# A change to a kernel

A Trainium2 kernel in Tile. Each change is traced through the code before it is run; then its result is given, and at the end why.

## The inputs

From the reference program:

~~~python
D_MODEL = 1024
BATCH = 1
SEQ = 256
DEPTH = 2
GRID_W = 64
CTX_LEN = 256
N_MIXERS = 3
HEAD_DIM = 64
ROPE_BASE = 10000.0
ROPE_PAIRS_PER_AXIS = HEAD_DIM // 4
Q_BLOCK = 128
NORM_EPS = 1e-6
NEG_INF = -1e30
DIFF_HEADS = D_MODEL // (2 * HEAD_DIM)
NA_HEADS = D_MODEL // HEAD_DIM
NA_KH_MAX = 8
NA_KW = 16
SWA_HEADS = D_MODEL // HEAD_DIM
SWA_KV_HEADS = SWA_HEADS // 4
SWA_WINDOW = 128
D_FF = 2816
CONV_W = 3
N_LAYERS_A = (DEPTH + N_MIXERS - 1) // N_MIXERS
N_LAYERS_B = (DEPTH + N_MIXERS - 2) // N_MIXERS
N_LAYERS_C = (DEPTH + N_MIXERS - 3) // N_MIXERS
N_BRANCH = 4
BRANCH_WIDTH = D_MODEL // N_BRANCH
NSA_HEADS = BRANCH_WIDTH // HEAD_DIM
NSA_CMP_LEN = 32
NSA_CMP_STRIDE = 16
NSA_CMP_HIDDEN = 2 * HEAD_DIM
NSA_SEL_LEN = 64
NSA_N_SEL = 16
NSA_WINDOW = 512
NSA_FORCE_BONUS = 1.0e4
POOL_WINDOWS = (2, 4, 8, 16)
POOL_GROUP = BRANCH_WIDTH // len(POOL_WINDOWS)
CONV_WIDTH = 3
FOX_HEADS = BRANCH_WIDTH // HEAD_DIM
ROPE_THETA = 500000.0
ROPE_DIM = HEAD_DIM // 4
def setup_inputs(seed=0):
    out = dict(first_inputs(seed))
    for name, value in second_inputs(seed + 1).items():
        if name != "x":
            out[name + "_2"] = value
    return out
def setup_inputs(seed=0):
    import zlib
    import numpy as np
    out = dict(_drawn_inputs(seed))
    spreads = {}
    factors = {'cmp_pos_2': 4.752, 'cmp_b1_2': 23.454, 'cmp_b2_2': 8.0}
    for name, (base, spread) in spreads.items():
        noise = np.random.default_rng([zlib.crc32(name.encode()), seed]).standard_normal(out[name].shape)
        drawn = base * np.exp(spread * noise) if base else spread * noise
        out[name] = __import__('jax').numpy.asarray(drawn.astype(out[name].dtype))
    for name, factor in factors.items():
        out[name] = (out[name] * factor).astype(out[name].dtype)
    return out
~~~

## The kernel

This version passes the check below. Parts that the changes do not touch are left out, as marked.

~~~python
import math
from contextlib import ExitStack
import numpy as np
import concourse.bass as bass
import concourse.tile as tile
from concourse import mybir
F32 = mybir.dt.float32
F32R = mybir.dt.float32r
AF = mybir.ActivationFunctionType
ALU = mybir.AluOpType
AX = mybir.AxisListType
PS = bass.MemoryType.PSUM
P = 128
D = 1024
KC = 8
T = 256
# ... lines 17 to 25 left out
ADAV = [(0, 5, k) for k in range(KC)] + [(1, v, k) for v in (0, 1, 2, 3, 4, 5) for k in range(KC)]
def _chunks(w, order):
    k, n = w.shape
    v = w.reshape(k // P, P, n // P, P).transpose(2, 1, 0, 3)
    return v[np.asarray(order)]
def _pairs(w, order):
    v = _chunks(w, order)
    n = v.shape[0]
    return v.reshape(n // 2, 2, P, -1).transpose(0, 2, 1, 3).reshape(n // 2, P, -1)
def _cols(v):
    v = np.asarray(v)
    v = v.reshape(v.shape[:-1] + (v.shape[-1] // P, P))
    return np.moveaxis(v, -1, 0)
class Pack:
    def __init__(self):
        self.off, self.parts, self.n = {}, [], 0
    def add(self, name, a):
        a = np.asarray(a, dtype=np.float32)
        a = a.reshape(P, -1)
        self.off[name] = (self.n, self.n + a.shape[1])
        self.parts.append(a)
        self.n += a.shape[1]
# ... lines 48 to 162 left out
def _layout_second(a, i):
    t1, wvs, mg, wb, wo, w1, w2, pw = [], [], [], [], [], [], [], []
    for l in range(DEPTH):
        w = i["w_in_2"][l]
        kc, vc, ks, vs, kw, vw = (w[:, 256 + 64 * j : 320 + 64 * j] for j in range(6))
        q, g, po, cv = w[:, 0:256], w[:, 640:652], w[:, 652:908], w[:, 908:1676]
        fq, fk, fv = w[:, 1676:1932], w[:, 1932:2188], w[:, 2188:2444]
        f, ga, me = w[:, 2444:2448][:, HORD], w[:, 2448:3472], w[:, 3472:]
        g = np.concatenate([g[:, 4 * j : 4 * j + 4][:, HORD] for j in range(3)], axis=1)
        tw = np.concatenate([kc, vc, ks, kw, kw, ks, q, fq, fk, po, cv, ga], axis=1)
        t1.append(_chunks(tw, range(tw.shape[1] // P)).reshape(-1, P, KC * P))
        vv = np.concatenate([vs, vw, fv, g, f], axis=1)
        wvs.append(vv.reshape(2, 4, P, 400).transpose(0, 2, 1, 3).reshape(2, P, 1600))
        mc = _chunks(me, range(32)).reshape(4, 8, P, KC * P)
        mg.append(mc.transpose(1, 2, 0, 3).reshape(8, P, 4, KC * P))
        b = i["w_branch_2"][l].reshape(4, 2, P, 8, P)
        wb.append(b.transpose(3, 2, 0, 1, 4).reshape(8, P, 1024))
        wo.append(_pairs(i["w_out_2"][l], range(8)))
        c1 = i["cmp_w1_2"][l].reshape(2, 32, 64, P)
        w1.append(c1.transpose(0, 2, 1, 3).reshape(P, 2, 2048).transpose(1, 0, 2))
        c2 = i["cmp_w2_2"][l]
        w2.append(np.concatenate([c2[0], c2[0], c2[1]], axis=1))
# ... lines 185 to 188 left out
        pw.append(z.transpose(1, 0, 2).reshape(P, 256))
    a["t1"], a["wvs"], a["mg"], a["wbr"] = np.stack(t1), np.stack(wvs), np.stack(mg), np.stack(wb)
    a["wo2"], a["cw1"] = np.stack(wo), np.stack(w1)
    a["cw2pw"] = np.concatenate([np.stack(w2), np.stack(pw)], axis=2)
class K:
# ... lines 194 to 197 left out
    def nm(self, s):
        self.uid += 1
        return f"{s}_{self.uid}"
    def pool(self, name, bufs=1, space=None):
# ... lines 202 to 204 left out
    def t(self, pool, shape, tag, dt=F32, bufs=None):
        kw = {} if bufs is None else {"bufs": bufs}
        return pool.tile(shape, dt, tag=tag, name=self.nm(tag), **kw)
# ... lines 208 to 212 left out
        self.ps = ctx.enter_context(self.pool("ps", space=PS))
# ... lines 214 to 223 left out
        nc.vector.memset(self.cs, 0.0)
        nc.scalar.activation(self.cs[:, :, 0:2], cc, AF.Silu)
        self.ada = [self.t(self.per, [P, 6, KC, 2], f"ada{l}") for l in range(DEPTH)]
        self.nA = [[self.t(self.per, [P, KC, 2], f"nA{l}{w}") for w in range(2)] for l in range(DEPTH)]
    def C(self, name):
        if name in self.co:
            a, b = self.co[name]
            return self.cst[:, a:b]
        a, b = self.co2[name]
        return self.cst2[:, a:b]
    def V(self, name):
        a, b = self.vo[name]
        return self.vec[:, a:b]
# ... lines 237 to 249 stand in the diff
        ps = self.sb()
        for _ in range(n):
            self.nc.tensor.matmul(ps[:, 0:T], z[:, 0:P], z, start=True, stop=True)
    def split(self, raw, n):
        nc = self.nc
        hi = self.t(self.st, [P, 1024], "whi", F32R, bufs=self.wb)
        lo = self.t(self.st, [P, 1024], "wlo", F32R, bufs=self.wb)
        nc.scalar.activation(hi[:, :n], raw, AF.Copy)
        self.nsplit += 1
        eng = nc.gpsimd if self.pool_every and self.nsplit % self.pool_every == 0 else nc.vector
        eng.tensor_tensor(lo[:, :n], raw, hi[:, :n].bitcast(F32), op=ALU.subtract)
        return hi, lo
    nsplit, pool_every = 0, 0
    wb = 4
    def wload(self, src, units):
# ... lines 265 to 268 left out
        for u in units:
            out.append(self.split(raw[:, o : o + u], u))
            o += u
        return out
    def mm3(self, ps, w, wsl, x, start, stop):
# ... lines 274 to 276 left out
        if self.plan or self.pin:
            self.tc.keep_in_program_order(first)
        nc.tensor.matmul(ps, wh, x[1], start=False, stop=False)
        nc.tensor.matmul(ps, wl, x[0], start=False, stop=stop)
# ... lines 281 to 288 left out
    def step(self):
        self.plan.pop(0)[1]()
# ... lines 291 to 295 left out
    def hilo(self, hi, lo, src, scale=None):
        nc = self.nc
        nc.scalar.activation(hi, src, AF.Copy)
        nc.vector.tensor_tensor(lo, src, hi.bitcast(F32), op=ALU.subtract)
    def ada_load(self, p, raw=None):
        if raw is None:
            raw = self.t(self.st, [P, 2048], "raw", bufs=3)
        self.nc.sync.dma_start(raw, self.i["ada"][p])
        return raw
    def ada_piece(self, p, raw=None):
        self.ada_columns(p, *self.ada_parts(p, raw))
    def ada_parts(self, p, raw=None):
        nc = self.nc
# ... lines 309 to 315 stand in the diff
                    ps[32 * j : 32 * j + 32, 0:256],
                    self.cs[:, 4 * r + j, :],
                    raw[:, 4 * r + j, :],
                    start=(r == 0),
                    stop=(r == 1),
                    tile_position=(0, 32 * j),
                )
# ... lines 323 to 328 stand in the diff
            nc.tensor.transpose(ps[:, 256 + P * v : 256 + P * v + P], part[:, v * P : (v + 1) * P], self.ident)
        (v0, k0), (v1, k1) = PIECES[p]
        ab = self.V("adab").rearrange("p (l v k) -> p l v k", l=DEPTH, v=6)[:, 0, v0 : v1 + 1, k0 : k1 + 1]
        dst = self.ada[0][:, v0 : v1 + 1, k0 : k1 + 1, :].rearrange("p v k c -> p (v k) c") if v0 == v1 else self.ada[0][:, v0 : v1 + 1, k0, :]
        ab = ab.rearrange("p v k -> p (v k)").rearrange("p (a o) -> p a o", o=1)
        col = self.t(self.nrm, [P, 2, 2], "acol", bufs=2)
        nc.vector.tensor_reduce(
            col, ps[:, 256:512].rearrange("p (v j i) -> p v i j", v=2, j=4)[:, :, 0:2, :], axis=AX.X, op=ALU.add
        )
        nc.vector.tensor_tensor(dst, col, ab.to_broadcast([P, 2, 2]), op=ALU.add)
        for v, k in PIECES[p]:
            self.ada_gain(0, v, k)
    def ada_gain(self, l, v, k):
# ... lines 342 to 347 left out
    def ada_steps(self, pool, n, after):
# ... lines 349 to 357 left out
        for _ in range(n):
# ... lines 359 to 373 left out
    def ada_vector(self, g):
        nc = self.nc
        l, v, _ = ADAV[g * KC]
# ... lines 377 to 391 left out
    def norm_add(self, s, x, gain=1.0):
        nc = self.nc
        if s["k"] == 0:
            s["acc"] = self.t(self.nrm, [P, T], "nacc" + s["tag"], bufs=1)
            nc.scalar.activation(s["acc"], x, AF.Square, scale=gain)
        else:
# ... lines 398 to 400 left out
            eng.tensor_tensor(s["acc"], s["acc"], sq, op=ALU.add)
        s["k"] += 1
    def norm_pairs(self, s, x, pool, pin=False):
        nc = self.nc
        for k in range(KC // 2):
            sq = self.t(pool, [P, 512], "p", bufs=4).rearrange("p (e t) -> p e t", e=2)
            first = nc.scalar.activation(sq, x[:, 2 * k : 2 * k + 2, :], AF.Square)
            if pin and k == 0:
                self.tc.keep_in_program_order(first)
# ... lines 410 to 413 left out
    def keep(self, ins):
        if self.ordered:
            self.tc.keep_in_program_order(ins)
    ordered = False
    def norm_mean(self, s):
        nc = self.nc
        ps = self.misc()
        ones = self.C("onesD")
        for t in range(2):
            o = ps[:, 2 * t : 2 * t + 2]
            parts = [s["pair"][:, e, :] for e in range(2)] if "pair" in s else [s["acc"]]
# ... lines 425 to 436 left out
    def norm_bcast(self, rstd):
        nc = self.nc
        ps = self.misc((P, T))
# ... lines 440 to 468 left out
        nc = self.nc
        z = self.t(pool, [P, 2, KC, T + 2], "v", F32R)
        self.fz = z[:, 0], z[:, 1]
        b = self.ada[l][:, 3, :, :]
        nc.scalar.activation(z[:, 0, :, T : T + 2], b, AF.Copy)
        nc.vector.tensor_tensor(z[:, 1, :, T : T + 2], b, z[:, 0, :, T : T + 2].bitcast(F32), op=ALU.subtract)
    def scale_fz(self, l, m):
        nc = self.nc
        x, a = self.xT[:, m, 0:T], self.nA[l][1][:, m, 0:1]
        hi, lo = self.fz[0][:, m, 0:T], self.fz[1][:, m, 0:T]
        nc.scalar.activation(hi, x, AF.Copy, scale=a)
        nc.vector.scalar_tensor_tensor(lo, x, a, hi.bitcast(F32), op0=ALU.mult, op1=ALU.subtract)
    def up_z(self, l, j, accs=None):
# ... lines 482 to 488 stand in the diff
    def up_z_late(self, l, js, late):
# ... lines 490 to 496 stand in the diff
        for ws, pss in res:
            for which in range(2):
                self.proj(pss[which], ws[which], self.fz[0], self.fz[1], T + 2, kcs=range(KC - late, KC))
        return res
    def ffn(self, l, halves, h_hi, h_lo, sts, mid=None, pre=(), bc=None):
        nc, i = self.nc, self.i
        n = T * len(halves)
        cw = self.V("fcw").rearrange("p (l t c) -> p l t c", l=DEPTH, t=3)
        cb = self.V("fcb").rearrange("p (l c) -> p l c", l=DEPTH)
        with self.pool(f"ffn{l}") as fp:
            def up(j, jj, ghi, glo, ws=None, groups=(halves,), pz=None):
                if ws is None:
                    ws = self.wload(i["up"][l, j], [1024, 1024])
                for gr in groups:
                    ns = len(gr)
                    m = T * ns
                    cols = slice(T * gr[0], T * gr[0] + m)
                    us = []
                    for which in range(2):
                        c = which * NF + j
                        if pz:
                            ps = self.t(self.nrm, [P, T], "nt", bufs=5)
                            shift = self.t(self.nrm, [P, 2], "nvar", bufs=2)
                            nc.vector.tensor_copy(shift, pz[which][:, T : T + 2])
# ... lines 521 to 527 stand in the diff
                        pv = ps.rearrange("p (s t) -> p s t", s=ns)
                        uv = u.rearrange("p (s t) -> p s t", s=ns)
                        nc.vector.scalar_tensor_tensor(
                            uv[:, :, 1:T], pv[:, :, 0 : T - 1], cw[:, l, 0, c : c + 1], uv[:, :, 1:T],
                            op0=ALU.mult, op1=ALU.add,
                        )
                        nc.vector.scalar_tensor_tensor(
                            uv[:, :, 0 : T - 1], pv[:, :, 1:T], cw[:, l, 2, c : c + 1], uv[:, :, 0 : T - 1],
                            op0=ALU.mult, op1=ALU.add,
                        )
                        us.append(u)
                    nc.scalar.activation(us[1], us[1], AF.Silu)
                    nc.gpsimd.tensor_tensor(us[0], us[0], us[1], op=ALU.mult)
                    self.hilo(ghi[:, jj, cols], glo[:, jj, cols], us[0])
                return us[0][:, 0:1]
# ... lines 543 to 549 stand in the diff
                    self.mm3(ps, w, slice(o * P, o * P + P), (ghi[:, kc, c], glo[:, kc, c]), kc == 0, kc == NFH - 1)
                for q, h in enumerate(gr):
                    c = slice(T * h, T * h + T)
                    nc.vector.scalar_tensor_tensor(
                        self.xT[:, m, c], ps[:, T * q : T * q + T], self.ada[l][:, 5, m, h : h + 1], self.xT[:, m, c],
                        op0=ALU.mult, op1=ALU.add,
                    )
                    if s == 1:
                        if l == 0:
                            self.norm_add(sts[h], self.xT[:, m, c])
                        else:
                            self.first_res(m)
            for s in range(2):
                ghi = self.t(fp, [P, NFH, n], "ghi", F32R)
                glo = self.t(fp, [P, NFH, n], "glo", F32R)
                first = 0
                if s == 0:
                    first = len(pre)
                    for j, (ws, pz) in enumerate(pre):
                        up(j, j, ghi, glo, ws, [(0,)], pz)
                    if len(halves) == 2:
                        held = [p[0] for p in pre]
                        for j in range(first, 2):
                            held.append(self.wload(i["up"][l, j], [1024, 1024]))
# ... lines 574 to 584 left out
                for m in range(8):
# ... lines 586 to 590 left out
                    if s == 1 and m >= 6 and len(halves) == 2:
                        late.append((ws, m))
# ... lines 593 to 608 left out
    def chain(self, n, l, w, h, st, hh, done=None):
        r = []
        def mean():
            self.ordered = True
            r.append(self.norm_rstd(st))
            self.ordered = False
        def rest():
# ... lines 616 to 620 left out
            if done is not None:
                done.append(bc)
        self.plan = [[n[0], mean], [n[1], rest]]
    def layer0(self):
        nc, i = self.nc, self.i
        with ExitStack() as cx:
# ... lines 627 to 647 left out
            ada_in(2)
            self.warm(14)
            hhi, hlo = self.new_h()
            v = self.t(hp, [P, 4128], "v")[:, 0:4096].rearrange("p (t e) -> p t e", t=4)
            def vacc(vps, kc, w, o, between=None):
                for e, (a, b) in enumerate(((0, 0), (0, 1), (1, 0))):
                    for (tt, hf), ps in vps.items():
                        c = slice(tt * P, tt * P + P)
                        f = slice(o + 512 * hf, o + 512 * hf + 512)
                        nc.tensor.matmul(
                            ps, (hhi, hlo)[a][:, kc, c], w[b][:, f], start=(kc == 0 and e == 0), stop=(kc == KC - 1 and e == 2)
                        )
                    if between and e == 0:
                        between()
# ... lines 662 to 668 stand in the diff
                self.norm_pairs(sts[0], self.xT[:, :, 0:T], hp)
                rstd = self.norm_rstd(sts[0])
                parts = self.ada_parts(0, ada[0])
                bcs[0] = self.norm_bcast(rstd)
                self.ada_columns(0, *parts)
                for kc in range(2):
                    hi = self.t(self.st, [P, 1024], "whi", F32R, bufs=self.wb)
                    lo = self.t(self.st, [P, 1024], "wlo", F32R, bufs=self.wb)
                    ws.append((hi, lo))
                    nc.scalar.activation(hi, avs[kc], AF.Copy)
                    tmp = self.t(self.nrm, [P, T], "nt", bufs=5)
                    A, B = self.nA[0][0][:, kc, 0:1], self.ada[0][:, 0, kc, 0:1]
                    h = hhi[:, kc, 0:T], hlo[:, kc, 0:T]
                    nc.vector.scalar_tensor_tensor(tmp, self.xT[:, kc, 0:T], A, bcs[0], op0=ALU.mult, op1=ALU.mult)
# ... lines 683 to 688 left out
            for kc in range(1, KC):
# ... lines 690 to 693 left out
                if kc > 1:
                    ws.append(self.split(avs[kc], 1024))
# ... lines 696 to 700 left out
                for j in (0, 1) if kc == 1 else (kc,):
# ... lines 702 to 706 left out
                    vacc({k: a for k, a in vps.items() if k[0] >= 2}, j, ws[j], 0)
            vout(vps)
# ... lines 709 to 725 left out
            fill = list(range(KC, len(PIECES)))
            def proj(h):
                ws = self.wload(i["aqk"][h], [1024, 1024])
                res = []
                for which in range(2):
                    ps = self.acc()
                    self.proj(ps, ws[which], hhi, hlo, 512)
                    raw = self.xT[:, which, :]
                    nc.scalar.activation(raw, ps, AF.Copy)
                    self.rope1(hp, raw[:, 0:256], rope)
                    res.append(self.scaled_split(hp, raw, "qk"[which], 512, 0.125 if which == 0 else 1.0))
# ... lines 737 to 739 left out
            vps = {(2, 0): self.sb(), (3, 0): self.sb()}
            for kc in range(KC):
                if kc % 4 == 0:
                    ws = self.wload(i["av1"][kc // 4], [1024, 1024])
                vacc(vps, kc, ws[kc % 4 // 2], 512 * (kc % 2))
            vout(vps, 1)
            def wo(half, m, gr, acc):
                k = T * len(gr)
                ps = acc((P, k))
                w, o = wos[half, m // 4][m % 4 // 2], 512 * (m % 2)
                for e in range(4):
                    c = slice(T * gr[0], T * gr[0] + k)
                    x = (ohi[:, 4 * half + e, c], olo[:, 4 * half + e, c])
                    self.mm3(ps, w, slice(o + e * P, o + e * P + P), x, e == 0, e == 3)
                for q, h in enumerate(gr):
                    c = slice(T * h, T * h + T)
                    nc.vector.scalar_tensor_tensor(
                        self.xT[:, m, c], ps[:, T * q : T * q + T], self.ada[0][:, 2, m, h : h + 1], self.xT[:, m, c],
                        op0=ALU.mult, op1=ALU.add,
                    )
                    if half:
                        self.norm_add(sts[h], self.xT[:, m, c])
                        if h == 0:
                            self.scale_fz(0, m)
# ... lines 764 to 769 stand in the diff
                if h < 7:
                    nxt = proj(h + 1)
                for _ in range((2,2,2,2,1,1,1,1)[h]):
                    self.ada_piece(fill.pop(0))
                if h == 6:
                    for hf in range(2):
                        c = slice(T * hf, T * hf + T)
                        nc.sync.dma_start(self.xT[:, 0:2, c], i["xin"][hf, :, 0:2, :])
                    wo_load(0, 1)
                    for m in (4, 5):
                        wo(0, m, (0, 1), self.acc)
                if h == 7:
                    for m in (6, 7):
                        wo(0, m, (0, 1), self.acc)
                    wo_load(0, 0)
                    for m in (2, 3, 0, 1):
                        wo(0, m, (0, 1), self.acc)
            self.pool_every = 0
            sts = [self.norm_new("xc"[h]) for h in range(2)]
            late = []
            self.new_fz(hp, 0)
            for u in range(2):
# ... lines 792 to 807 stand in the diff
        if self.stop == "l0a":
            return None
        st3 = [self.norm_new("xc"[h]) for h in range(2)]
        self.pool_every = 0
        nxt = []
        def mid(h):
            if not nxt:
                nxt.extend(self.new_h())
            if h == 0:
                self.chain((7, 5), 1, 0, 0, st3[0], nxt)
            else:
                self.chain((6, 3), 1, 0, 1, st3[1], nxt)
        self.ffn(0, (0, 1), hh[0], hh[1], st3, mid, pre, bc)
        self.pool_every = 2
        return nxt
    def proj_v(self, w_in, hhi, hlo, v):
        nc = self.nc
        for hf in range(2):
            ws = {}
            def part(tts):
                vps = {tt: self.acc() if tt < 2 else self.sb() for tt in tts}
                for kc in range(KC):
# ... lines 830 to 833 left out
                    for tt in tts:
                        c = slice(tt * P, tt * P + P)
                        self.mm3r(
                            vps[tt], (hhi[:, kc, c], hlo[:, kc, c]), (w[0][:, o : o + 512], w[1][:, o : o + 512]),
                            kc == 0, kc == KC - 1,
                        )
                for tt in tts:
                    nc.scalar.activation(v[:, tt, hf * 512 : hf * 512 + 512], vps[tt], AF.Copy)
# ... lines 842 to 847 left out
    def proj(self, ps, w, hhi, hlo, n, n0=0, kcs=range(KC)):
# ... lines 849 to 853 left out
    def layer1(self, hh):
        nc, i = self.nc, self.i
        with ExitStack() as cx:
# ... lines 857 to 862 left out
            def qk(h):
                ws = self.wload(i["bqk"][h], [1024, 1024])
                ps = self.acc((P, 256))
                self.proj(ps, ws[0], hhi, hlo, 256)
                q = self.scaled_split(hp, ps, "q", 256, 0.125)
                ps = self.acc()
                self.proj(ps, ws[1], hhi, hlo, 512)
                return q, self.scaled_split(hp, ps, "k", 512, 1.0)
            self.pool_every = 3
            nxt = qk(0)
            for h in range(8):
                q, k = nxt
                self.na_pair(hp, h, q, k, v, ohi, olo)
                if h < 7:
                    nxt = qk(h + 1)
            self.pool_every = 2
            st2 = self.norm_new("x")
            self.new_fz(hp, 1)
            for m2 in range(4):
# ... lines 882 to 888 stand in the diff
                    )
                    self.norm_add(st2, self.xT[:, m, 0:256])
                    self.scale_fz(1, m)
            hhi, hlo = self.new_h()
# ... lines 893 to 899 stand in the diff
            return None
        self.fst = [self.norm_new("x"), self.norm_new("c")]
        self.ffn(1, (0,), hhi, hlo, None, None, pre, bc)
    def na_pair(self, hp, h, q, k, v, ohi, olo):
        nc = self.nc
        bias = self.t(hp, [P, 2, 2, 256], "nab", bufs=2)
        nc.sync.dma_start(bias, self.i["nab"][h].rearrange("p (j b t) -> p j b t", j=2, b=2))
        pT = self.t(hp, [P, 2, 4, 256], "pT", bufs=2)
        for b in range(2):
            sps = self.scores(q, k, slice(b * P, b * P + P), slice(0, 512))
            for j in range(2):
                sp = sps[j]
                nc.vector.tensor_tensor(sp[:, 0:256], sp[:, 0:256], bias[:, j, b, :], op=ALU.add)
                nm = self.t(hp, [P, 4], "nm", bufs=4)
                nc.vector.tensor_reduce(nm[:, 0:1], sp, axis=AX.X, op=ALU.max, negate=True)
                p = self.t(hp, [P, 512], "p", bufs=4)
                nc.scalar.activation(p, sp, AF.Exp, bias=nm[:, 0:1], accum_out=nm[:, 1:2])
                nc.vector.reciprocal(nm[:, 2:3], nm[:, 1:2])
                nc.gpsimd.tensor_scalar(p, p, nm[:, 2:3], 0.0, op0=ALU.mult, op1=ALU.add)
                tp = self.misc()
# ... lines 920 to 922 left out
        o = self.misc((P, 256))
# ... lines 924 to 947 left out
    def mm3r(self, ps, x, w, start, stop):
        nc = self.nc
        first = nc.tensor.matmul(ps, x[0], w[0], start=start, stop=False)
        if self.plan or self.pin:
            self.tc.keep_in_program_order(first)
        nc.tensor.matmul(ps, x[0], w[1], start=False, stop=False)
        nc.tensor.matmul(ps, x[1], w[0], start=False, stop=stop)
        self.tick()
    def scaled_split(self, pool, src, tag, n, scale):
        nc = self.nc
        hi = self.t(pool, [P, n], tag + "hi", F32R, bufs=2)
        lo = self.t(pool, [P, n], tag + "lo", F32R, bufs=2)
        nc.scalar.activation(hi, src, AF.Copy, scale=scale)
        if scale == 1.0:
            nc.vector.tensor_tensor(lo, src, hi.bitcast(F32), op=ALU.subtract)
        else:
            nc.vector.scalar_tensor_tensor(lo, src, scale, hi.bitcast(F32), op0=ALU.mult, op1=ALU.subtract)
        return hi, lo
    def scores(self, q, k, qs, ks):
        sps = [self.sb() for _ in range(2)]
        n = ks.stop - ks.start
# ... lines 969 to 975 stand in the diff
        sw = self.t(pool, [P, 256], "sw", bufs=1)
        nc.vector.stream_shuffle(sw, x, [(j + 16) % 32 for j in range(32)])
        nc.gpsimd.tensor_tensor(sw, sw, tab[:, 1, :], op=ALU.mult)
        nc.vector.tensor_tensor(x, x, tab[:, 0, :], op=ALU.mult)
        nc.vector.tensor_tensor(x, x, sw, op=ALU.add)
    def diff_head(self, hp, h, q, k, v, nlam, ohi, olo):
        nc = self.nc
        o_ps = self.misc((P, 4, P))
        for g in range(2):
            nk = 512 if g == 0 else 256
            kt0 = 0 if g == 0 else 2
            nkt = nk // P
            aT = self.t(hp, [P, nkt, 256], f"aT{g}", bufs=1)
            for b in range(2):
# ... lines 990 to 992 left out
                sps = self.scores(q, k, slice(qt * P, qt * P + P), slice(512 - nk, 512))
                for j in range(2):
                    sp = sps[j]
                    nc.vector.tensor_reduce(nm[:, j : j + 1], sp[:, :nk], axis=AX.X, op=ALU.max, negate=True)
                    p = self.t(hp, [P, 512], "p", bufs=4)
                    nc.scalar.activation(
                        p[:, :nk], sp[:, :nk], AF.Exp, bias=nm[:, j : j + 1], accum_out=nm[:, 2 + j : 3 + j]
                    )
                    ps.append(p)
                nc.vector.reciprocal(nm[:, 4:6], nm[:, 2:4])
                nc.vector.tensor_tensor(nm[:, 5:6], nm[:, 5:6], nlam, op=ALU.mult)
                nc.gpsimd.tensor_scalar(ps[1][:, :nk], ps[1][:, :nk], nm[:, 5:6], 0.0, op0=ALU.mult, op1=ALU.add)
                nc.vector.scalar_tensor_tensor(
                    ps[0][:, :nk], ps[0][:, :nk], nm[:, 4:5], ps[1][:, :nk], op0=ALU.mult, op1=ALU.add
                )
                tp = self.misc()
                for t in range(nkt):
                    nc.tensor.transpose(tp[:, t * P : t * P + P], ps[0][:, t * P : t * P + P], self.ident)
                nc.scalar.activation(
                    aT[:, :, b * P : b * P + P], tp[:, :nk].rearrange("p (k t) -> p k t", k=nkt), AF.Copy
# ... lines 1013 to 1028 left out
        tp = self.misc()
# ... lines 1030 to 1047 left out
    def hybrid(self, l, st, ns_out):
# ... lines 1049 to 1072 left out
        def weights(c):
            if not queue:
                n = 2 if c < 24 else 1
                raw = t(self.st, [P, 2048], "raw", bufs=3)
                nc.sync.dma_start(
                    raw[:, : n * 1024].rearrange("p (c f) -> p c f", c=n),
                    i["t1"][l, c : c + n].rearrange("c p f -> p c f"),
                )
                queue.extend(raw[:, 1024 * e : 1024 * e + 1024] for e in range(n))
            return self.split(queue.pop(0), 1024)
        def chunk(c):
            w = weights(c)
            ps = self.acc((P, T))
            self.proj(ps, w, zhi, zlo, T)
            return ps
        def chunks_late(cs, late):
# ... lines 1089 to 1095 stand in the diff
            return pss
        def rope2(ps, which, tag):
            o = t(hp, [P, T], tag)
            sw = s1()
            nc.vector.stream_shuffle(sw, ps, [j + 8 if j < 8 else j - 8 if j < 16 else j for j in range(32)])
            nc.gpsimd.tensor_tensor(sw, sw, rt[:, 1, :], op=ALU.mult)
            if which == 0:
                nc.vector.scalar_tensor_tensor(o, ps, 0.125, rt[:, 0, :], op0=ALU.mult, op1=ALU.mult)
                nc.vector.scalar_tensor_tensor(o, sw, 0.125, o, op0=ALU.mult, op1=ALU.add)
            else:
                nc.vector.tensor_tensor(o, ps, rt[:, 0, :], op=ALU.mult)
                nc.gpsimd.tensor_tensor(o, o, sw, op=ALU.add)
            return o
        kvT = t(hp, [P, T + 16], "kvT")
        nc.gpsimd.memset(kvT[:, T : T + 16], 0.0)
        pss = chunks_late(range(3), 2)
        nc.vector.tensor_tensor(kvT[:, 0:T], pss[0], bc, op=ALU.mult)
# ... lines 1113 to 1119 stand in the diff
                kc = 4 * u + k
                w = ws[k // 2]
                c = slice(400 * (k % 2), 400 * (k % 2) + 400)
                for tt in range(2):
                    ts_ = slice(tt * P, tt * P + P)
                    self.mm3r(
                        vps[tt][:, 0:400], (zhi[:, kc, ts_], zlo[:, kc, ts_]), (w[0][:, c], w[1][:, c]), kc == 0, kc == KC - 1
                    )
        vs = t(ho, [P, 2, 400], "vs")
        for tt in range(2):
            nc.scalar.activation(vs[:, tt, :], vps[tt][:, 0:400], AF.Copy, scale=rstd[:, tt : tt + 1])
        kcT, vc = self.compress_out(l, hp, self.compress_in(l, hp, kvT), wcp)
        gate = t(hp, [P, 2, 12], "gate")
        nc.scalar.activation(gate, vs[:, :, 384:396], AF.Tanh, scale=0.5)
        nc.vector.tensor_scalar(gate, gate, 0.5, 0.5, op0=ALU.mult, op1=ALU.add)
        pT = {}
        for kind, ty in (("slc", 1), ("win", 2)):
            pT[kind] = t(hp, [P, 2, 4, T], "pT", bufs=2)
            for b in range(2):
                nk = P * (b + 1)
                sp = [self.sb((P, 2, T)) for _ in range(2)]
                for c in range(2):
# ... lines 1142 to 1148 stand in the diff
                    nc.vector.tensor_tensor(d, d, cm, op=ALU.add)
                self.softmax4(hp, sp, nk, b, pT[kind], gate[:, b, 4 * ty : 4 * ty + 4])
        pcT = t(hp, [P, 4, T], "big", bufs=4)[0:16]
        for b in range(2):
            self.cmp_probs(hp, q, kcT, b, gate, pcT)
        o_nsa = []
        for c in range(2):
            o = self.misc((P, T))
            for n, (kind, vcol) in enumerate((("slc", 0), ("win", 64))):
                for kt in range(2):
                    for j in range(2):
                        nc.tensor.matmul(
                            o[64 * j : 64 * j + 64, kt * P : T], vs[:, kt, vcol : vcol + 64],
                            pT[kind][:, kt, 2 * j + c, kt * P : T],
# ... lines 1163 to 1170 left out
            o_nsa.append(oT)
        self.pool_every = 2
        fq, fk = [], []
        for c in range(2):
            o = t(hp, [P, T], f"fq{c}")
            nc.vector.scalar_tensor_tensor(o, chunk(5 + c), 0.125, bc, op0=ALU.mult, op1=ALU.mult)
            fq.append(o)
        for c in range(2):
            o = t(hp, [P, T], f"fk{c}")
            nc.vector.tensor_tensor(o, chunk(7 + c), bc, op=ALU.mult)
            fk.append(o)
        cq, fm0, fm1 = self.forget(l, hp, vs)
        fT = t(hp, [P, 2, 4, T], "pT", bufs=2)
        for b in range(2):
            nk = P * (b + 1)
            fm = (fm0, fm1)[b]
            sp = [self.sb((P, 2, T)) for _ in range(2)]
# ... lines 1188 to 1194 stand in the diff
            self.softmax4(hp, sp, nk, b, fT, None)
        o_fox = []
        for c in range(2):
            o = self.misc((P, T))
            for kt in range(2):
                for j in range(2):
                    vcol = 128 + 64 * (2 * c + j)
                    nc.tensor.matmul(
                        o[64 * j : 64 * j + 64, kt * P : T], vs[:, kt, vcol : vcol + 64], fT[:, kt, 2 * j + c, kt * P : T],
                        start=(kt == 0), stop=(kt == 1), tile_position=(0, 64 * j),
                    )
            oT = t(ho, [P, T], f"ofox{c}")
            nc.scalar.activation(oT, o, AF.Copy)
            o_fox.append(oT)
        pls = []
        icnt = C("icnt").rearrange("p (c t) -> p c t", c=2)
        for c in range(2):
# ... lines 1212 to 1229 left out
            pls.append(pl)
# ... lines 1231 to 1233 left out
        for c in range(2):
            o = s1()
            nc.vector.tensor_tensor(o, chunk(11 + c), bc, op=ALU.mult)
            cxs.append(o)
        for c in range(2):
            o = s1()
            nc.vector.tensor_tensor(o, chunk(13 + c), bc, op=ALU.mult)
            cbs.append(o)
        for c in range(2):
# ... lines 1243 to 1252 left out
            o_conv.append(y)
        o_pool = []
        for c, pl in enumerate(pls):
            ps = self.misc((P, T))
# ... lines 1257 to 1259 left out
            o_pool.append(o)
# ... lines 1261 to 1277 left out
        if l == 0:
            for kc in range(KC):
                x = self.xT[:, kc, 0:T]
                self.tc.keep_in_program_order(
                    nc.gpsimd.tensor_scalar(x, x, V("nout")[:, kc : kc + 1], 0.0, op0=ALU.mult, op1=ALU.add)
                )
                self.tc.keep_in_program_order(nc.gpsimd.tensor_tensor(x, x, b1, op=ALU.mult))
        ha.close()
        self.pool_every = 0
        hp = cx.enter_context(self.pool(f"hb{l}"))
        ahi = t(hp, [P, KC, T], "ahi", F32R)
        alo = t(hp, [P, KC, T], "alo", F32R)
        for n in range(8):
            (wb,) = self.wload(i["wbr"][l, n], [1024])
            wm = []
            for e in range(2):
# ... lines 1294 to 1300 stand in the diff
                nc.scalar.activation(m, m, AF.Tanh, scale=0.5)
                pb = self.misc((P, T))
                for c in range(2):
                    self.mm3(
                        pb, wb, slice((2 * b + c) * P, (2 * b + c) * P + P), (ghi[:, 2 * b + c, :], glo[:, 2 * b + c, :]),
                        c == 0, c == 1,
                    )
                dst = acc if b == 0 else m
                nc.vector.scalar_tensor_tensor(dst, m, 1.0, pb, op0=ALU.add, op1=ALU.mult)
                if b:
                    nc.gpsimd.tensor_tensor(acc, acc, m, op=ALU.add)
            nc.scalar.activation(ahi[:, n, :], acc, AF.Copy, scale=0.5)
            nc.vector.scalar_tensor_tensor(
                alo[:, n, :], acc, 0.5, ahi[:, n, :].bitcast(F32), op0=ALU.mult, op1=ALU.subtract
            )
        if l == 0:
            self.new_z(1)
        for m2 in range(4):
# ... lines 1319 to 1325 stand in the diff
                if l == 0:
                    self.scale_z(1, m)
                self.norm_add(ns_out, x)
                if l == 1 and self.stop != "h1":
                    self.final_chunk(m)
        cx.close()
    def compress_in(self, l, hp, kvT):
        nc, t, V = self.nc, self.t, self.V
        blk = t(hp, [P, 32, 32], "big", bufs=4)
        nc.gpsimd.memset(blk, 0.0)
        pos = V("pos").rearrange("p (l i o) -> p l i o", l=DEPTH, o=1)
        for a in range(2):
            for kv in range(2):
# ... lines 1339 to 1345 left out
        ps = self.misc()
        raws = [t(hp, [P, 2048], "pT", bufs=2) for _ in range(2)]
# ... lines 1348 to 1360 left out
    def compress_out(self, l, hp, part, wcp):
        nc, t, V, C = self.nc, self.t, self.V, self.C
        ps2 = self.misc()
# ... lines 1364 to 1373 left out
        ps3 = self.misc()
# ... lines 1375 to 1391 left out
    def softmax4(self, hp, sp, nk, b, pT, gate):
        nc, t = self.nc, self.t
        nm = t(hp, [P, 16], "nm4", bufs=3)
        for j in range(2):
            nc.vector.tensor_reduce(nm[:, 2 * j : 2 * j + 2], sp[j][:, :, :nk], axis=AX.X, op=ALU.max, negate=True)
        p = t(hp, [P, 4, T], "big", bufs=4)
        for hd in range(4):
            nc.scalar.activation(
                p[:, hd, :nk], sp[hd // 2][:, hd % 2, :nk], AF.Exp, bias=nm[:, hd : hd + 1], accum_out=nm[:, 4 + hd : 5 + hd]
# ... lines 1401 to 1404 left out
        for hd in range(4):
            nc.gpsimd.tensor_scalar(p[:, hd, :nk], p[:, hd, :nk], nm[:, 8 + hd : 9 + hd], 0.0, op0=ALU.mult, op1=ALU.add)
        for kt in range(nk // P):
            tp = self.misc((P, 4, P))
# ... lines 1409 to 1411 left out
    def cmp_probs(self, hp, q, kcT, b, gate, pcT):
        nc, t, C = self.nc, self.t, self.C
        ps = self.sb((P, 2, 2, 16))
# ... lines 1415 to 1432 left out
        tp = self.misc((16, 4, P))
# ... lines 1434 to 1436 left out
    def forget(self, l, hp, vs):
# ... lines 1438 to 1450 left out
        ps = self.misc()
# ... lines 1452 to 1457 left out
        fm0 = t(hp, [P, 4, P], "fm0")
        fm1 = t(hp, [P, 4, T], "big", bufs=4)
        cm = C("causal").rearrange("p (o t) -> p o t", o=1).to_broadcast([P, 4, P])
        for kt in range(2):
            cb = self.misc((P, 4, P))
            for hd in range(4):
                c = cq[:, kt, hd : hd + 1].to_broadcast([P, P])
                nc.tensor.matmul(cb[:, hd, :], c, self.ident, start=True, stop=True)
            if kt == 0:
                nc.vector.tensor_tensor(fm0, cm, cb, op=ALU.subtract)
                nc.vector.tensor_scalar(fm1[:, :, 0:P], cb, -1.0, None, op0=ALU.mult)
            else:
                nc.vector.tensor_tensor(fm1[:, :, P:T], cm, cb, op=ALU.subtract)
# ... lines 1471 to 1477 stand in the diff
                    tiles[2 * (kc // 4) + tt][:, P * (kc % 4) : P * (kc % 4) + P],
                    self.zout[:, kc, tt * P : tt * P + P], self.ident,
                )
        rstd = self.norm_rstd(st)
        with self.pool("outp") as op:
            for n, ps in enumerate(tiles):
                tt, c = n % 2, 512 * (n // 2)
                ob = self.t(op, [P, 512], "ob", bufs=4)
                if tt == 0:
                    nc.scalar.activation(ob, ps, AF.Copy, scale=rstd[:, tt : tt + 1])
                else:
                    nc.vector.tensor_scalar(ob, ps, rstd[:, tt : tt + 1], None, op0=ALU.mult)
                nc.sync.dma_start(self.out[tt * P : tt * P + P, c : c + 512], ob)
# ... lines 1491 to 1496 left out
    def emit_out(self, x0):
        nc = self.nc
        with self.pool("outp") as op:
            for tt in range(2):
                ob = self.t(op, [P, D], "ob", bufs=2)
                for hf in range(2):
                    ps = self.misc()
# ... lines 1504 to 1537 left out
def kernel(**inputs):
# ... lines 1539 to 1544 left out
    ins = {
        k[3:]: nc.dram_tensor(k, v.shape, mybir.dt.from_np(v.dtype), kind="ExternalInput").ap() for k, v in arrays.items()
# ... lines 1547 to 1552 left out
~~~

## The check

Each version is built for the chip and then run in the instruction-level simulator with its race detector on. The run must end, and the outputs must be finite and agree with the reference within bounds. A version can fail by a data race, a semaphore race, a deadlock, NaN or inf, wrong values, a read of memory that it has not written, or a refusal by the build. The simulator fills memory that was never written with NaN and refuses most reads of bytes that still belong to an earlier tile. Tile gives a tile its slot at its first write; tiles of one tag take their slots in the order in which the code first writes them, while other ready work may be reordered; a deadlock over slots is found when the kernel is built. The race detector takes semaphore waits and drains, with what follows from them, as order. Queue order serves between TensorE's matmuls and transposes, except in the row-tile case below; on another engine it does not order a compute instruction's write after an earlier compute instruction's read, whatever the distance. It also counts as data races, when nothing orders them, two engines on one PSUM bank and 32-partition quadrant, reads included; two matmuls from different row tiles of one tiling mode into one bank and quadrant; and two Pool instructions in which different Q7 cores both read or both write the same 16 partitions, the cores being counted from each operand's start partition. A wait on an engine's compute instruction covers its earlier compute instructions. Most reads of SBUF or PSUM bytes last written under another tensor's name are refused, padding included.

## Change 1, to the kernel above

~~~diff
--- before.py
+++ after.py
@@ -237,13 +237,13 @@
     def acc(self, shape=(P, 512)):
         return self.t(self.ps, list(shape), "acc", bufs=2)
     def misc(self, shape=(P, 512)):
-        return self.t(self.ps, list(shape), "misc", bufs=3)
+        return self.t(self.ps, list(shape), "misc", bufs=2)
     def sb(self, shape=(P, 512)):
-        return self.t(self.ps, list(shape), "S", bufs=3)
-    def acc5(self, shape=(P, 512)):
-        self.turn = (self.turn + 1) % 5
-        return self.acc(shape) if self.turn % 2 else self.sb(shape)
-    turn = 0
+        return self.t(self.ps, list(shape), "S", bufs=4)
+    def acc6(self, shape=(P, 512)):
+        self.turn = (self.turn + 1) % 3
+        return self.acc(shape) if self.turn == 1 else self.sb(shape)
+    turn, next_accs = 0, ()
     def warm(self, n):
         z = self.t(self.nrm, [P, T], "nbc", bufs=3)
         self.nc.gpsimd.memset(z, 0.0)
@@ -309,7 +309,7 @@
         if raw is None:
             raw = self.ada_load(p)
         raw = raw.rearrange("p (k c) -> p k c", k=KC)
-        ps = self.misc()
+        ps = (self.sb if self.heads else self.misc)()
         for r in range(2):
             for j in range(4):
                 nc.tensor.matmul(
@@ -323,6 +323,7 @@
         part = self.t(self.nrm, [P, 256], "apart", bufs=2)
         nc.scalar.activation(part, ps[:, 0:256], AF.Copy)
         return ps, part
+    heads = False
     def ada_columns(self, p, ps, part):
         nc = self.nc
         for v in range(2):
@@ -482,7 +483,7 @@
         ws = self.wload(self.i["up"][l, j], [1024, 1024])
         pss = []
         for which in range(2):
-            ps = (accs[which] if accs else self.acc5)((P, T + 2))
+            ps = (accs[which] if accs else self.acc6)((P, T + 2))
             self.proj(ps, ws[which], self.fz[0], self.fz[1], T + 2)
             pss.append(ps)
         return ws, pss
@@ -490,7 +491,7 @@
         res = []
         for j in js:
             ws = self.wload(self.i["up"][l, j], [1024, 1024])
-            pss = [self.acc5((P, T + 2)) for _ in range(2)]
+            pss = [self.acc6((P, T + 2)) for _ in range(2)]
             res.append((ws, pss))
             for which in range(2):
                 self.proj(pss[which], ws[which], self.fz[0], self.fz[1], T + 2, kcs=range(KC - late))
@@ -521,7 +522,7 @@
                             nc.vector.tensor_tensor(ps, pz[which][:, 0:T], bc, op=ALU.mult)
                             nc.scalar.activation(ps, ps, AF.Identity, bias=shift[:, 0:1])
                         else:
-                            ps = self.acc5((P, m))
+                            ps = (self.next_accs.pop() if self.next_accs else self.acc6)((P, m))
                             self.proj(ps, ws[which], h_hi, h_lo, m, T * gr[0])
                         u = self.t(fp, [P, n], f"u{which}", bufs=2)[:, :m]
                         nc.scalar.activation(u, ps, AF.Identity, scale=cw[:, l, 1, c : c + 1], bias=cb[:, l, c : c + 1])
@@ -543,7 +544,7 @@
             def down(ws, m, gr, ghi, glo, s):
                 k = T * len(gr)
                 c0 = T * gr[0]
-                ps = self.acc5((P, k))
+                ps = self.acc6((P, k))
                 for kc in range(NFH):
                     w, o = (ws[0], kc) if kc < 6 else (ws[1], kc - 6)
                     c = slice(c0, c0 + k)
@@ -662,7 +663,7 @@
             def vout(vps, h0=0):
                 for (tt, hf), ps in vps.items():
                     nc.scalar.activation(v[:, tt, (h0 + hf) * 512 : (h0 + hf) * 512 + 512], ps, AF.Copy)
-            vps = {(0, 0): self.acc(), (0, 1): self.acc(), (1, 0): self.sb(), (1, 1): self.sb(), (2, 0): self.sb(), (3, 0): self.misc()}
+            vps = {(0, 0): self.acc(), (0, 1): self.acc(), (1, 0): self.sb(), (1, 1): self.sb(), (2, 0): self.sb(), (3, 0): self.sb()}
             bcs, ws = [None, None], []
             front = {k: a for k, a in vps.items() if k[0] < 2}
             with self.tc.manual_schedule(engines={nc.tensor.engine, nc.scalar.engine, nc.vector.engine}):
@@ -764,6 +765,7 @@
             wos = {}
             def wo_load(half, u):
                 wos[half, u] = self.wload(i["awo"][half, u], [1024, 1024])
+            self.heads = True
             for h in range(8):
                 q, k = nxt
                 self.diff_head(hp, h, q, k, v, nlam, ohi, olo)
@@ -792,16 +794,16 @@
                 wo_load(1, u)
                 for m in range(4 * u, 4 * u + 4):
                     if m < 3:
-                        wo(1, m, (0, 1), self.acc5)
+                        wo(1, m, (0, 1), self.acc6)
                     else:
                         late.append(m)
             hh = self.new_h()
             for m in late:
                 self.pin = True
-                wo(1, m, (0,), self.acc5)
+                wo(1, m, (0,), self.acc6)
             bc = self.normed(0, 1, (0,), sts, hh)
             for m in late:
-                wo(1, m, (1,), self.acc5)
+                wo(1, m, (1,), self.acc6)
             self.chain((8, 16), 0, 1, 1, sts[1], hh)
             pre = [self.up_z(0, 0)]
             self.flush()
@@ -882,7 +884,7 @@
                 ws = self.wload(i["bwo"][m2], [1024, 1024])
                 for e in range(2):
                     m = 2 * m2 + e
-                    ps = self.acc5((P, 256))
+                    ps = self.acc6((P, 256))
                     self.proj(ps, ws[e], ohi, olo, 256)
                     nc.vector.scalar_tensor_tensor(
                         self.xT[:, m, 0:256], ps, self.ada[1][:, 2, m, 0:1], self.xT[:, m, 0:256], op0=ALU.mult, op1=ALU.add
@@ -893,7 +895,8 @@
             done = []
             self.chain((14, 8), 1, 1, 0, st2, (hhi, hlo), done)
             pre = self.up_z_late(1, range(2), 2)
-            pre.append(self.up_z(1, 2, (self.misc, self.misc)))
+            pre.append(self.up_z(1, 2))
+            self.next_accs = [self.misc, self.misc]
             self.flush()
             bc = done[0]
         if self.stop == "l1a":
@@ -969,7 +972,9 @@
         for e, (a, b) in enumerate(((0, 0), (0, 1), (1, 0))):
             for j in range(2):
                 r = slice(64 * j, 64 * j + 64)
-                self.nc.tensor.matmul(sps[j][:, :n], q[a][r, qs], k[b][r, ks], start=(e == 0), stop=(e == 2))
+                mm = self.nc.tensor.matmul(sps[j][:, :n], q[a][r, qs], k[b][r, ks], start=(e == 0), stop=(e == 2))
+                if e or j:
+                    self.tc.keep_in_program_order(mm)
         return sps
     def rope1(self, pool, x, tab):
         nc = self.nc
@@ -1089,7 +1094,7 @@
             ws, pss = [], []
             for c in cs:
                 ws.append(weights(c))
-                pss.append(self.acc5((P, T)))
+                pss.append(self.acc6((P, T)))
                 self.proj(pss[-1], ws[-1], zhi, zlo, T, kcs=range(KC - late))
             for w, ps in zip(ws, pss):
                 self.proj(ps, w, zhi, zlo, T, kcs=range(KC - late, KC))
@@ -1113,7 +1118,7 @@
         kA = rope2(pss[1], 1, "kA")
         kB = rope2(pss[2], 1, "kB")
         q = [rope2(chunk(3 + c), 0, f"q{c}") for c in range(2)]
-        vps = [self.misc() for _ in range(2)]
+        vps = [self.sb() for _ in range(2)]
         for u in range(2):
             ws = self.wload(i["wvs"][l, u], [800, 800])
             for k in range(4):
@@ -1142,7 +1147,11 @@
                     for j in range(2):
                         r = slice(64 * j, 64 * j + 64)
                         kk = kA if (kind == "slc") == (j == 0) else kB
-                        nc.tensor.matmul(sp[j][:, c, :nk], q[c][r, b * P : b * P + P], kk[r, 0:nk], start=True, stop=True)
+                        mm = nc.tensor.matmul(
+                            sp[j][:, c, :nk], q[c][r, b * P : b * P + P], kk[r, 0:nk], start=True, stop=True
+                        )
+                        if c or j:
+                            self.tc.keep_in_program_order(mm)
                 for j in range(2):
                     d = sp[j][:, :, nk - P : nk]
                     cm = C("causal").rearrange("p (o t) -> p o t", o=1).to_broadcast([P, 2, P])
@@ -1188,7 +1197,11 @@
             for c in range(2):
                 for j in range(2):
                     r = slice(64 * j, 64 * j + 64)
-                    nc.tensor.matmul(sp[j][:, c, :nk], fq[c][r, b * P : b * P + P], fk[c][r, 0:nk], start=True, stop=True)
+                    mm = nc.tensor.matmul(
+                        sp[j][:, c, :nk], fq[c][r, b * P : b * P + P], fk[c][r, 0:nk], start=True, stop=True
+                    )
+                    if c or j:
+                        self.tc.keep_in_program_order(mm)
             for hd in range(4):
                 d = sp[hd // 2][:, hd % 2, :nk]
                 nc.vector.scalar_tensor_tensor(d, d, cq[:, b, hd : hd + 1], fm[:, hd, :nk], op0=ALU.add, op1=ALU.add)
@@ -1294,7 +1307,7 @@
                 wm += self.wload(i["mg"][l, n].rearrange("p c f -> p (c f)")[:, 2048 * e : 2048 * e + 2048], [1024, 1024])
             acc = t(hp, [P, T], "macc", bufs=2)
             for b in range(4):
-                ps = self.acc5((P, T))
+                ps = self.acc6((P, T))
                 self.proj(ps, wm[b], zhi, zlo, T)
                 m = t(hp, [P, T], "mm", bufs=2)
                 nc.vector.tensor_tensor(m, ps, bc, op=ALU.mult)
@@ -1319,7 +1332,7 @@
             ws = self.wload(i["wo2"][l, m2], [1024, 1024])
             for e in range(2):
                 m = 2 * m2 + e
-                ps = self.acc5((P, T))
+                ps = self.acc6((P, T))
                 self.proj(ps, ws[e], ahi, alo, T)
                 x = self.xT[:, m, 0:T]
                 nc.vector.tensor_tensor(x, ps, x, op=ALU.add)
@@ -1471,7 +1484,7 @@
         return cq, fm0, fm1
     def final(self, st):
         nc = self.nc
-        tiles = [self.misc(), self.misc(), self.sb(), self.sb()]
+        tiles = [self.sb() for _ in range(4)]
         for kc in range(KC):
             for tt in range(2):
                 nc.tensor.transpose(
~~~

### Trace

1. Hunks in order.
 - `misc` goes from 3 to 2 slots and `S` from 3 to 4; `acc5` becomes `acc6` with period 3; `next_accs = ()` is added.
 - `ada_parts` takes its bank from `sb` when `heads` is set. `heads = False` is a class default.
 - `up_z`, `up_z_late`, `up` and `down` use `acc6`; `up` first pops `next_accs`.
 - Layer 0's `(3, 0)` moves from `misc` to `sb`. `self.heads = True` stands before the head loop. The half-1 `wo` calls take `acc6`.
 - Layer 1: `bwo` takes `acc6`; the third pre pair moves from two `misc` to `acc6`; `next_accs = [misc, misc]`.
 - `scores`, the slc/win scores and the fox scores pin their later matmuls in program order.
 - Hybrid: `chunks_late`, merge and `wo2` take `acc6`; `vps` moves to `sb`.
 - `final` takes four `sb` tiles.

2. PSUM space. Each tile is at most 512 fp32, which is 2 KiB, one bank; `(P, T + 2)` is 258 fp32. Before: 2 + 3 + 3 = 8 banks. After: acc 2 + misc 2 + S 4 = 8 banks. The Trainium skill's page on PSUM gives 8 banks per partition, so the sum is exact and fits.

3. `acc6` rotation. `turn` runs 1, 2, 0, 1, 2, 0, giving acc, S, S, acc, S, S. Any six consecutive calls take 2 acc and 4 S, whatever the phase. Six tiles can be live, provided nothing else holds `acc` or `S`.

4. Layer 0 opening. `vps` holds acc, acc, and S for `(1,0)`, `(1,1)`, `(2,0)`, `(3,0)`: 2 acc and 4 S. Could another `sb` be wanted meanwhile? `warm(14)` takes one S earlier; its last matmul ends its life, and both it and the following `vacc` matmuls use all 128 rows, so TensorE queue order serves. The first `ada_parts(0, ada[0])` runs with `heads` False, so it takes `misc`.

5. `misc` inside that manual schedule. Order: `norm_rstd` (tile M1), `ada_parts` (M2, held to `ada_columns`), `norm_bcast` (M3). With 2 slots M3 needs M1 released. M3's matmul consumes `rstd`, computed from M1, so M1's reads come before it anyway. M2 is held meanwhile: two live, no cycle. Previously `(3, 0)` held one of three once written, so two were left for the later part too; that part has the same number now. The bodies between `norm_mean` and `norm_bcast` are left out.

6. Head loop. In `diff_head`, code order of `misc` is `tp` for g0 b0, g0 b1, then `o_ps` at its first write, then `tp` for g1, then the `tp` after the loop. Does `tp()` starve with two slots? `o_ps = self.misc(...)` takes no slot at the call; after its first write it holds one and each `tp` for g1 rotates through the other, freed by the `aT` copy. `aT` has its own SBUF tags, so the copy does not wait on `o_ps`. An ada piece using `misc` would have competed, and `heads` sends it to S: pairs of scores (2) plus one ada tile (1) against four S slots. The PV lines are left out, but no printed line needs a third.

7. Ada tile in S. Its writes are column tiles `tile_position=(0, 32 * j)`, outputs in distinct quadrants, K = 128. The ACT copy of `ps[:, 0:256]` produces `part`, which the transposes read, so they follow it; the DVE reduce follows the transposes. No two engines meet on the bank unordered. `heads` stays True afterwards, but `fill` has 2·4 + 1·4 = 12 pops, and a later `ada_piece` would only take S.

8. Row tiles in S banks. `scores` sends rows 0–63 to `sps[0]` and rows 64–127 to `sps[1]`, and an odd number of ada tiles shifts which bank gets which half. Can two row tiles meet on one bank? A slot passes on only after the old tile's readers finish; those waited for its matmuls, so the new writer follows through a semaphore. Within a call the two halves write different tiles. The slc and fox loops likewise keep `sp[j]` to row half `j`; `start=True` twice in one bank hits disjoint columns with one-shot products, so cleared bits lose nothing.

9. `keep_in_program_order(mm)`. The handle is what `nc.tensor.matmul` returns, as in `mm3`'s `first`. The first matmul of each set stays free; the rest follow in program order. A cycle would need program order itself to be infeasible for slots: two S tiles, then their readers, with four slots. Each earlier instruction's data comes only from earlier code, so the added order closes no loop through data.

10. Layer 1 pre. Eight `bwo` tiles are read by DVE and released. Then `up_z_late` takes four and `up_z(1, 2)` two: all 2 acc and 4 S. The chain's mean and broadcast take `misc`, with both slots free. `flush` stands before `ffn` and would run anything of the chain still left.

11. `next_accs` in `ffn(1)`. For j = 0, 1, 2 `pz` is given, so no pop occurs. j = 3 pops twice, shape (P, 256), into `misc`; the chain's misc tiles precede it. j = 4 returns to `acc6`, whose oldest slots were freed by the `pz` reads of j = 0. The class default `()` is falsy, so layer 0 never pops. The pre reads are `shift` and a product into SBUF `ps`, neither waiting on a new PSUM bank.

12. Hybrid. `vps` takes two S after `chunk(3 + c)`; the accumulation has only those, and the two ACT copies release them before the slc scores need S. `forget` has `ps`, then `cb` twice; each `cb` is read by DVE before the next needs its slot, so two suffice. `compress_in`/`compress_out` take three misc tiles in succession with readers left out; the printed lines do not show three live at once. The `o` loops hold one, and softmax's `tp` precedes them.

13. `final`. Four S tiles are first written in order 0, 1, 2, 3: kc 0 gives tiles 0, 1 and kc 4 gives 2, 3. All four fit, earlier S tiles having been read by the `wo2` adds. `norm_rstd` has `misc` to itself. Each column block of each bank is written (kc % 4 = 0..3) before the copy.

14. Weighing. No race, unwritten read or value change appears: arithmetic and its order are the same, only banks differ. The main residual risk is a build deadlock if an omitted line holds three `misc` at once. The riskiest new use is the six-tile pre group taking every acc and S bank, closed by `next_accs = [self.misc, self.misc]` for j = 3 and by the `pz` reads that free banks for j = 4. The forecast is that it should pass.

Verdict before the run: it passes the check (chance of passing: 82 in 100).

### Result

The version passed the check. It also gave the right result on a Trainium2 chip.

## Why change 1 passed

A near version deadlocked:

~~~text
DeadlockException: Deadlock detected!
Tile misc_2746_16476 (needed by I-16477, InstMatmult from kernel.py::427) is waiting for a slot of tag 'misc' of pool 'ps' (bufs=2); all of that tag's slots are held by misc_2742_16456, misc_2743_16457.
If the tiles on a line above must be live at the same time, raise bufs= for their tag or give some of them another tag.
  line 1562, in kernel: with tile.TileContext(nc, schedule_with_timeline_sim=True) as tc:
~~~

From that version to this one:

~~~diff
--- before.py
+++ after.py
@@ -1485,5 +1485,5 @@
     def final(self, st):
         nc = self.nc
-        tiles = [self.misc(), self.misc(), self.sb(), self.sb()]
+        tiles = [self.sb() for _ in range(4)]
         for kc in range(KC):
             for tt in range(2):
~~~

`misc` drops to `bufs=2`, so the dangerous place is `final`. The four transpose tiles stay live until the `ob` copies, which need `scale=rstd[:, tt : tt + 1]` or its `tensor_scalar` form. `rstd` comes from `self.norm_rstd(st)`, which is called after the tiles are written and reaches `ps = self.misc()` in `norm_mean`. The body of `norm_rstd` is left out, but the matmul at line 427 that the message names stands two lines below `parts` in `norm_mean`, since the change shifts that function down by one line.

The near version kept `[self.misc(), self.misc(), self.sb(), self.sb()]`. Its two `misc` tiles waited for `rstd`, and `rstd` waited for a third `misc` slot: a cycle. The message fits. misc_2742 and misc_2743 hold both slots, and misc_2746, which a matmul needs, waits for one; the skipped 2744 and 2745 are likely the two `S` tiles. With three slots the old kernel had one to spare.

`tiles = [self.sb() for _ in range(4)]` breaks the cycle. The four tiles fill the four `S` slots, and both `misc` slots stay free for the norm. The rule, that a slot passes on only when its tile is released, comes from the message.

Layer 1's `pre` has a similar shape: six tiles wait for `bc`. `pre.append(self.up_z(1, 2))` puts them in the two `acc` and four `S` slots, leaving `misc` to the chain.

The trace in hindsight. The forecast was right. Step 13 decided it: four `S` tiles fit and "`norm_rstd` has `misc` to itself". It did not spell out the cycle through `rstd` that the old list would have made; step 14 called the six-tile `pre` group riskiest, whereas the near version broke in `final`. Step 10's recount holds: four tiles plus two make six, which are 2 `acc` and 4 `S`. Steps 5, 6 and 12 rested on left-out lines. The pass settles their doubt whether more than two `misc` tiles must be live at once, since the build found no deadlock.

To carry over. When a PSUM tag loses a slot, look for tiles held until a statistic is ready, and count whether the chain that computes that statistic still has a free slot of its own tag.
